# A change to a kernel

A Trainium2 kernel in raw Bass. Each change is traced through the code before it is run; then its result is given, and at the end why.

## The inputs

From the reference program:

~~~python
D_MODEL = 1024
BATCH = 1
SEQ = 512
DEPTH = 2
CHUNK = 64
N_MIXERS = 4
HEAD_DIM = 64
ROT_DIM = HEAD_DIM // 4
ROPE_THETA = 500000.0
NORM_EPS = 1e-6
QBLK = 128
NEG_INF = -1e30
A_HEADS = D_MODEL // HEAD_DIM
A_KV_HEADS = 4
WINDOW = 128
WIN_CHUNKS = WINDOW // CHUNK
B_HEADS = D_MODEL // (2 * HEAD_DIM)
C_HEADS = D_MODEL // HEAD_DIM
C_LOOKBACK = 8
MAX_REL = 256
D_HEADS = D_MODEL // HEAD_DIM
D_KV_HEADS = 4
IDX_HEADS = 8
IDX_DIM = 64
TOPK_MAX = 256
D_FF = 2816
CONV_W = 3
A_IN = (A_HEADS + 2 * A_KV_HEADS) * HEAD_DIM
B_IN = 3 * B_HEADS * 2 * HEAD_DIM
C_IN = 3 * C_HEADS * HEAD_DIM
D_IN = (D_HEADS + 2 * D_KV_HEADS) * HEAD_DIM + IDX_HEADS * IDX_DIM + IDX_DIM + IDX_HEADS
kernel_name = 'hybrid_chunk_causal_interleaved_trunk'
_drawn_inputs = setup_inputs
def setup_inputs(seed: int = 0) -> dict:
    key = jax.random.key(seed)
    ks = iter(jax.random.split(key, 32))
    f32 = jnp.float32
    def w(shape, fan_in):
        return jax.random.normal(next(ks), shape, f32) * fan_in ** -0.5
    def gain(shape):
        return 1.0 + 0.02 * jax.random.normal(next(ks), shape, f32)
    def small(shape, sc):
        return sc * jax.random.normal(next(ks), shape, f32)
    na, nb, nc, nd = (_n_layers_of(i) for i in range(N_MIXERS))
    x = jax.random.normal(next(ks), (BATCH, SEQ, D_MODEL), f32)
    offset = jax.random.randint(next(ks), (BATCH, 1), 0, 4096, dtype=jnp.int32)
    positions = (offset + jnp.arange(SEQ, dtype=jnp.int32)[None, :]).astype(jnp.int32)
    return {
        'x': x,
        'positions': positions,
        'attn_norm': gain((DEPTH, D_MODEL)),
        'ffn_norm': gain((DEPTH, D_MODEL)),
        'ffn_w_up': w((DEPTH, D_MODEL, 2 * D_FF), D_MODEL),
        'ffn_conv_w': w((DEPTH, CONV_W, D_FF), CONV_W),
        'ffn_conv_b': small((DEPTH, D_FF), 0.02),
        'ffn_w_down': w((DEPTH, D_FF, D_MODEL), D_FF),
        'a_w_in': w((na, D_MODEL, A_IN), D_MODEL),
        'a_sinks': small((na, A_HEADS), 0.5),
        'a_w_out': w((na, A_HEADS * HEAD_DIM, D_MODEL), A_HEADS * HEAD_DIM),
        'b_w_in': w((nb, D_MODEL, B_IN), D_MODEL),
        'b_lam_q1': small((nb, HEAD_DIM), 0.1),
        'b_lam_k1': small((nb, HEAD_DIM), 0.1),
        'b_lam_q2': small((nb, HEAD_DIM), 0.1),
        'b_lam_k2': small((nb, HEAD_DIM), 0.1),
        'b_subln': gain((nb, 2 * HEAD_DIM)),
        'b_w_out': w((nb, B_HEADS * 2 * HEAD_DIM, D_MODEL), B_HEADS * 2 * HEAD_DIM),
        'c_w_in': w((nc, D_MODEL, C_IN), D_MODEL),
        'c_rel_bias': small((nc, C_HEADS, 2 * MAX_REL + 1), 0.1),
        'c_w_out': w((nc, C_HEADS * HEAD_DIM, D_MODEL), C_HEADS * HEAD_DIM),
        'd_w_in': w((nd, D_MODEL, D_IN), D_MODEL),
        'd_idx_knorm': gain((nd, IDX_DIM)),
        'd_w_out': w((nd, D_HEADS * HEAD_DIM, D_MODEL), D_HEADS * HEAD_DIM),
        'final_norm': gain((D_MODEL,)),
    }
def setup_inputs(seed=0):
    import zlib
    import numpy as np
    out = dict(_drawn_inputs(seed))
    spreads = {}
    factors = {'attn_norm': 2.726,
     'ffn_conv_b': 3.625,
     'a_sinks': 64.0,
     'b_lam_q2': 190.151,
     'b_subln': 49.122,
     'final_norm': 23.215}
    for name, (base, spread) in spreads.items():
        noise = np.random.default_rng([zlib.crc32(name.encode()), seed]).standard_normal(out[name].shape)
        drawn = base * np.exp(spread * noise) if base else spread * noise
        out[name] = __import__('jax').numpy.asarray(drawn.astype(out[name].dtype))
    for name, factor in factors.items():
        out[name] = (out[name] * factor).astype(out[name].dtype)
    return out
~~~

## The kernel

This version passes the check below. Parts that the changes do not touch are left out, as marked.

~~~python
from contextlib import ExitStack
from itertools import chain
import math
import concourse.bass as bass
from concourse import mybir
P = 128
T = 512
NT = T // P
D = 1024
KC = D // P
HD = 64
UW = 384
F = 2816
FB = F // P
# ... lines 15 to 17 left out
SCALE = HD ** -0.5
# ... lines 19 to 24 left out
UA, UB = 4, 8
FIRST_BACK = 3
OUT_BLOCKS = ((3, 3), (0, 3), (6, 2))
OUT_SLOT = (0, 1, 1)
OB = len(OUT_BLOCKS)
# ... lines 30 to 35 stand in the diff
        ("attnB", UB, KC * UW, 3, 4), ("outB", OB, None, 1, 4),
# ... lines 37 to 48 stand in the diff
F32 = mybir.dt.float32
F32R = mybir.dt.float32r
BF16 = mybir.dt.bfloat16
I32 = mybir.dt.int32
class Chain:
    def __init__(self, eng, sem):
        self.eng, self.sem, self.base, self.k = eng, sem, 0, 0
    def link(self, ins):
        ins.then_inc(self.sem, 1)
        self.k += 1
        self.eng.wait_ge(self.sem, self.base + self.k)
# ... lines 60 to 62 left out
    def enter(self, r, per, at=0):
        self.start, self.per = self.base + self.k - per * at, per
        self.base, self.k = r * per + self.start, 0
    def leave(self, turns):
        assert self.k == self.per, (self.k, self.per)
        self.base, self.k = self.start + self.per * turns, 0
def trunk(nc, x, positions, attn_norm, ffn_norm, ffn_w_up, ffn_conv_w, ffn_conv_b, ffn_w_down,
# ... lines 70 to 72 left out
    with ctx:
        def sb(name, shape, dt=F32, stack=ctx):
            return stack.enter_context(nc.sbuf_tensor(name, shape, dt))
        def sem(name):
            return ctx.enter_context(nc.semaphore(name))
# ... lines 78 to 84 stand in the diff
        with ExitStack() as st:
            h_hi = sb("h_hi", [P, KC, T], F32R, st)
        x_rows = sb("x_rows", [P, KC, T])
        h_lo = sb("h_lo", [P, KC, T], F32R)
        w_hi = sb("w_hi", [P, 2, KC * UW], F32R)
# ... lines 90 to 95 stand in the diff
        vecs = sb("vecs", [P, 240])
        vecT = vecs[:, 0:2 * R_ALL].rearrange("p (l r) -> p l r", l=2)
# ... lines 98 to 129 left out
        with ExitStack() as st:
            u_all = sb("u_all", [P, FB, T], F32, st)
# ... lines 132 to 143 stand in the diff
            vrow = sb("vrow", [P, 2, P], F32, st)
            pos_i = sb("pos_i", [NT, P], I32, st)
# ... lines 146 to 150 left out
            turns = sb("turns", [P, NT, HALF], F32, st)
            angneg = sb("angneg", [P, NT, HALF], F32, st)
# ... lines 153 to 158 stand in the diff
        LAST_MS = 4
        SQUARES_AT = (0, 3)
# ... lines 161 to 170 left out
        raw_landed = [sem("raw_landed0"), sem("raw_landed1")]
        hi_done = sem("hi_done")
        lo_done = sem("lo_done")
# ... lines 174 to 195 left out
        sslo_done = sem("sslo_done")
# ... lines 197 to 219 left out
        olo_done = sem("olo_done")
# ... lines 221 to 228 left out
        up_done = sem("up_done")
        conv_done = sem("conv_done")
        silu_done = sem("silu_done")
        u_done = sem("u_done")
        uhi_done = sem("uhi_done")
        ulo_done = sem("ulo_done")
# ... lines 235 to 240 stand in the diff
        y_ln = sem("y_ln")
        y_root = sem("y_root")
# ... lines 243 to 252 left out
        def first_x(kc, t=None):
# ... lines 254 to 287 left out
        def shifted(kept, tensor, u, half):
            rows = slice(half * HD, (half + 1) * HD)
# ... lines 290 to 293 left out
        block = ctx.enter_context(nc.Block())
        def first(ph):
            return PHASES[ph][0]
# ... lines 297 to 302 stand in the diff
        def out_block(dc):
            for b, (dc0, n) in enumerate(OUT_BLOCKS):
# ... lines 305 to 310 left out
        def part_done(ph, i, c=None):
            n = parts(ph)
            return i * n + (PHASES[ph][6] + (n if c is None else c + 1))
# ... lines 314 to 317 left out
        def in_turn(ph):
            return (1, 0) if ph == "down0" else range(parts(ph))
# ... lines 320 to 326 left out
        LAST = {"A": UA - 1, "B": UB - 1}
        def fill_no(kind, u, c):
# ... lines 329 to 336 stand in the diff
                eng.wait_ge(proj_done, i * NT + (NT * (UNIT0[ph[4]] + 1)))
# ... lines 338 to 344 stand in the diff
                eng.wait_ge(down_used, i + ((FB - 1) * l + 1))
        @block.sync
        def _(sp):
# ... lines 348 to 350 left out
            def load_attn(ph, s, i, chunks, signal):
                w, qw, kvw = (a_w_in, 256, 64) if ph == "attnA" else (b_w_in, P, P)
                wv = w[0].rearrange("(k p) n -> p k n", p=P)
                rv = raw[:, s, :].rearrange("p (k n) -> p k n", k=KC)
                sp.dma_start(rv[:, chunks, 0:qw], wv[:, chunks, bass.ds(i * qw, qw)]).then_inc(signal, 16)
                for side in range(2):
                    at = qw + side * kvw
                    sp.dma_start(rv[:, chunks, at:at + kvw],
                                 wv[:, chunks, bass.ds(i * kvw + (D if side == 0 else v_at(ph)), kvw)])\
                      .then_inc(signal, 16)
            def load(ph, s, turn, wait):
# ... lines 362 to 367 stand in the diff
                if ph[:4] == "attn":
                    load_attn(ph, s, i, slice(0, KC), raw_landed[s])
                elif ph[:3] == "out":
                    w = a_w_out if ph == "outA" else b_w_out
                    wv = w[0].rearrange("(k p) n -> p k n", p=P)
                    dc0, n = OUT_BLOCKS[s + turn]
                    rv = raw[:, s, 0:cols(ph, s + turn)].rearrange("p (k n) -> p k n", k=KC)
                    sp.dma_start(rv, wv[:, :, bass.ds(dc0 * P, n * P)])\
                      .then_inc(raw_landed[s], 16)
                elif ph[:2] == "up":
                    wv = ffn_w_up[int(ph[2])].rearrange("(k p) n -> p k n", p=P)
                    rv = raw[:, s, 0:cols(ph)].rearrange("p (k g n) -> p k g n", k=KC, g=2)
                    for g in range(2):
                        sp.dma_start(rv[:, :, g, :], wv[:, :, bass.ds(i * P + g * F, P)])\
                          .then_inc(raw_landed[s], 16)
                else:
# ... lines 384 to 389 stand in the diff
                n = CONVW * FB
                sp.dma_start(vrow[R_CONVW:R_CONVW + n, l, :],
# ... lines 392 to 408 left out
            sp.dma_start(vrow[R_SUBLN:R_SUBLN + 1, 1, :], b_subln).then_inc(vec_landed, 16)
            sp.dma_start(sink_in[:, :], a_sinks.partition_broadcast(P)).then_inc(sink_landed, 16)
            for i, v in enumerate((b_lam_q1, b_lam_k1, b_lam_q2, b_lam_k2)):
                sp.dma_start(lam[:, i, :], v.partition_broadcast(P)).then_inc(lam_landed, 16)
            for ph in ORDER:
# ... lines 414 to 426 stand in the diff
                            load(ph, s, r, "own")
            ov = out.rearrange("b (t p) d -> p (b t) d", p=P)
            half = D // 2
# ... lines 430 to 438 left out
        def _(pool):
# ... lines 440 to 445 left out
            pool.memset(ones_d, 1.0 / D).then_inc(const_done, 1)
            pool.memset(eps[:, :], EPS).then_inc(const_done, 1)
            pool.wait_ge(const_done, CONSTS)
# ... lines 449 to 454 stand in the diff
                pe.matmul(out_, a_lo, b_hi, start=start, stop=False)
                pe.matmul(out_, a_hi, b_lo, start=False, stop=False)
                return pe.matmul(out_, a_hi, b_hi, start=False, stop=stop)
# ... lines 458 to 856 left out
            def out_projection(l):
                pe.wait_ge(olo_done, NT * UA + UB * l)
                ph = ("outA", "outB")[l]
                for dc in range(KC):
# ... lines 861 to 863 left out
                    for c in range(parts(ph)):
                        n = KC // parts(ph)
                        rows = range(max(ahead, c * n), (c + 1) * n)
                        if rows:
                            pe.wait_ge(lo_done, part_done(ph, out_block(dc)[0], c))
                            out_products(l, dc, rows)
            ahead_b = stream_b()
            start_unit0("A")
            for u in range(UA - 2):
# ... lines 873 to 879 stand in the diff
                    if not is_first:
                        pe.wait_ge(u_done, r * 2 + (FB * l + s - 1))
                    wh = w_hi[:, s, 0:cols(ph)].rearrange("p (k g n) -> p k g n", k=KC, g=2)
                    wl = w_lo[:, s, 0:cols(ph)].rearrange("p (k g n) -> p k g n", k=KC, g=2)
# ... lines 884 to 890 stand in the diff
                            pe.wait_ge(hlo_done, KC * norm + kc + 1)
                        if is_first and s == 1 and g == 0 and kc == SQUARES_AT[l]:
                            mean_square(norm)
# ... lines 894 to 907 stand in the diff
                begun = set()
                for s, bank in order:
                    dc = turned(bank)
                    part = dc * parts(ph) // KC
                    if (s, part) not in begun:
                        pe.wait_ge(lo_done, part_done(ph, r * 2 + s, turn_of(ph, r * 2 + s, part)))
# ... lines 914 to 921 stand in the diff
                                stop=(is_last and s == 1))
                    if is_last and s == 1:
# ... lines 924 to 931 left out
            def down_tok_pair(r, is_first, is_last):
                ph = "down1"
                if is_first:
                    order = [(0, 2), (0, 3), (0, 0), (0, 1)] + [(1, t) for t in range(NT)]
                elif is_last:
                    order = [(0, 0), (0, 1), (1, 0), (0, 2), (1, 1), (1, 2)]
                else:
                    order = [(s, t) for s in range(2) for t in range(NT)]
                order = [(s, t, h) for s, t in order for h in range(2)]
# ... lines 941 to 946 stand in the diff
                for s, t, h in order:
                    if (s, h) not in begun:
                        pe.wait_ge(lo_done, part_done(ph, r * 2 + s, h))
# ... lines 950 to 957 stand in the diff
                                w_hi[:, s, c], w_lo[:, s, c],
                                start=(is_first and s == 0 and t < TURNED), stop=(is_last and s == 1))
                    if is_last and s == 1:
                        ins.then_inc(down_done, 1)
                    elif (s, t, h) == [x for x in order if x[0] == s][-1]:
# ... lines 963 to 970 stand in the diff
                        down_pair(l, r, False, False)
# ... lines 972 to 987 left out
        def _(act):
            def high(ph, s, turn, used=None, c=0, wait=None):
                if c >= parts(ph):
                    return
                n = cols(ph, s + turn if ph[:3] == "out" else 0) // parts(ph)
                at = slice(c * n, (c + 1) * n)
                first = c == (1 if ph == "down0" else 0)
                if used is not None and first:
                    wait_used(act, *used)
                if first if wait is None else wait:
                    act.wait_ge(raw_landed[s], landed(ph, s, turn) if isinstance(turn, int)
                                else turn * (16 * PHASES[ph][3]) + landed(ph, s, 0))
                act.activation(w_hi[:, s, at], raw[:, s, at], ACT.Copy).then_inc(hi_done, 1)
# ... lines 1001 to 1008 left out
            def high_whole(ph, b):
                for c in in_turn(following(ph, b)):
                    high_after(ph, b, c)
# ... lines 1012 to 1233 left out
            def after_out(l):
# ... lines 1235 to 1243 left out
                high_after(ph, 2)
                act.wait_ge(ss_done, KC * norm)
# ... lines 1246 to 1271 stand in the diff
                    for s in range(2):
                        wait_used(act, down, r * 2 + s)
# ... lines 1274 to 1405 left out
        def _(dve):
            own = Chain(dve, dve_self)
            def low_w(ph, s, i, c=0):
                if c >= parts(ph):
                    return
                n = cols(ph, i if ph[:3] == "out" else 0) // parts(ph)
                at = slice(c * n, (c + 1) * n)
                dve.wait_ge(hi_done, part_done(ph, i, turn_of(ph, i, c)))
                dve.tensor_tensor(w_lo[:, s, at], raw[:, s, at], w_hi[:, s, at].bitcast(F32),
                                  ALU.subtract).then_inc(lo_done, 1)
# ... lines 1416 to 1422 left out
            def low_whole(ph, b):
                for c in in_turn(following(ph, b)):
                    low_after(ph, b, c)
# ... lines 1426 to 1462 left out
            def low_qk(kind, u, c):
                dve.wait_ge(thi_done, fill_no(kind, u, c))
                src = ps[:, qk_bank(kind, u, c), :]
                if kind == "A" and c == 2:
                    for e in range(2):
                        rows = slice(e * HD, (e + 1) * HD)
                        ins = dve.tensor_tensor(keys_by_parity(kz_lo[rows, e, :]), src[rows, :]
# ... lines 1470 to 1473 left out
                elif kind == "A":
                    ins = dve.tensor_tensor(head_queries(qt_lo)[:, :, c, :], src.rearrange("p (g q) -> p g q", g=2 * NT),
                                            head_queries(qt_hi)[:, :, c, :].bitcast(F32), ALU.subtract)
                else:
                    ins = dve.tensor_tensor(qt_lo[:, c, :], src, qt_hi[:, c, :].bitcast(F32), ALU.subtract)
# ... lines 1479 to 1613 left out
            def low_out_a(u, t):
                dve.wait_ge(ohi_done, NT * u + t + 1)
                for e in range(2):
                    dst, src = outputs_a(ot_lo, u, t, e)
                    ins = dve.tensor_tensor(dst, src, outputs_a(ot_hi, u, t, e)[0].bitcast(F32),
# ... lines 1619 to 1753 left out
            def low_u(l, s, f):
                dve.wait_ge(uhi_done, f + (FB * l + 1))
                dve.tensor_tensor(u_lo[:, s, :], u_all[:, bass.ds(f, 1), :].rearrange("p a b -> p (a b)"),
                                  u_hi[:, s, :].bitcast(F32), ALU.subtract).then_inc(ulo_done, 1)
            def gate(l, s, f):
# ... lines 1759 to 1765 stand in the diff
                                                  in1=c[:, 1:], op0=ALU.mult, op1=ALU.add))
                dve.scalar_tensor_tensor(out=c[:, 2:], in0=a[:, 0:T - 2], scalar=w(R_CONVW),
                                         in1=c[:, 2:], op0=ALU.mult, op1=ALU.add).then_inc(conv_done, 1)
                dve.wait_ge(conv_done, f + (FB * l + 1))
                own.link(dve.tensor_tensor(a, ps[:, 2 * s + 1, :], rstd[:, :], ALU.mult))
                dve.wait_ge(silu_done, f + (FB * l + 1))
                dve.tensor_tensor(u_all[:, bass.ds(f, 1), :].rearrange("p a b -> p (a b)"), gated[:, s, :],
                                  a, ALU.mult).then_inc(u_done, 1)
            def turn_x(n):
                for k in range(2 * n, 2 * n + 2):
# ... lines 1776 to 1799 stand in the diff
                        for c in in_turn(down):
                            low_w(down, s, r * 2 + (s + 2), c)
# ... lines 1802 to 1965 left out
~~~

## The check

Each version is built for the chip and then run in the instruction-level simulator with its race detector on. The run must end, and the outputs must be finite and agree with the reference within bounds. A version can fail by a data race, a semaphore race, a deadlock, NaN or inf, wrong values, a read of memory that it has not written, or a refusal by the build. The simulator fills memory that was never written with NaN and refuses most reads of bytes that still belong to an earlier tile.

## Change 1, to the kernel above

~~~diff
--- before.py
+++ after.py
@@ -30,6 +30,7 @@
 PHASES = {}
 _first = _parts = 0
 _landed = (0, 0)
+PLAIN = (14, 6)
 for _name, _n, _cols, _dmas, _cut in (
         ("attnA", UA, KC * UW, 3, 4), ("outA", OB, None, 1, 4),
         ("up0", FB, KC * 2 * P, 2, 1), ("down0", FB, D, 1, 2),
@@ -37,12 +38,20 @@
         ("up1", FB, KC * 2 * P, 2, 1), ("down1", FB, D, 1, 2)):
     PHASES[_name] = (_first, _n, _cols, _dmas, _landed, _cut, _parts)
     _first += _n
-    _landed = tuple(_landed[_s] + 16 * _dmas * ((_n + _s) // 2) for _s in range(2))
-    _parts += _cut * _n
+    _plain = PLAIN[int(_name[2])] if _name[:2] == "up" else _n
+    _landed = tuple(_landed[_s] + 16 * _dmas * ((_plain + _s) // 2) + 48 * ((_n - _plain) // 2) for _s in range(2))
+    _parts += _cut * _plain
 ORDER = list(PHASES)
 R_CONVW, R_CONVB, R_ATTN, R_FFN, R_SUBLN, R_ALL = 0, 66, 88, 96, 104, 105
 CONSTS = 1 + HALF + 2
 TURNED = 2
+HK = KC // 2
+HT = T // 2
+QC = HK * P
+HALF_D = D // 2
+OPERANDS = ("B11", "B21", "B22", "T2", "T1", "T3", "T4")
+NEGATED = ("T1", "T2")
+SUM_COLS = 1024
 ALU = mybir.AluOpType
 ACT = mybir.ActivationFunctionType
 AX = mybir.AxisListType
@@ -78,7 +87,6 @@
         ident = sb("ident", [P, P])
         ones_r = sb("ones_r", [P, P], F32R)
         ones_d = ones_r[:, :].bitcast(F32)
-        spare = sb("spare", [P, 3 * P], BF16)
         nb = sb("nb", [P, NT, 4])
         sd = sb("sd", [P, NT, 4])
         y_ss, y_bias, y_rstd = nb[:, :, 0:2], sd[:, 0, :], sd[:, 1, :]
@@ -90,6 +98,8 @@
         w_lo = sb("w_lo", [P, 2, KC * UW], F32R)
         xT = sb("xT", [P, KC, T])
         raw = sb("raw", [P, 2, KC * UW])
+        with ExitStack() as st:
+            b21_ops = sb("b21_ops", [P, 2, 2 * T], F32R, st)
         htmp = sb("htmp", [P, 2, T])
         sq = sb("sq", [P, 2, T])
         rstd = sb("rstd", [P, T])
@@ -132,12 +142,20 @@
             u_align = sb("u_align", [P, 64], F32, st)
             u_hi = sb("u_hi", [P, 2, T], F32R, st)
             u_lo = sb("u_lo", [P, 2, T], F32R, st)
+            with ExitStack() as st_n:
+                conv_first = sb("conv_first", [P, T], F32, st_n)
+                s4_hi = sb("s4_hi", [P, QC], F32R, st_n)
+                gated_first = sb("gated_first", [P, T], F32, st_n)
+                s4_lo = sb("s4_lo", [P, QC], F32R, st_n)
             conv = sb("conv", [P, 2, T], F32, st)
             gated = sb("gated", [P, 2, T], F32, st)
             normed = sb("normed", [P, 2, T], F32, st)
-            ssacc = sb("ssacc", [P, T], F32, st)
-            ss_hi = sb("ss_hi", [P, T], F32R, st)
-            ss_lo = sb("ss_lo", [P, T], F32R, st)
+            with ExitStack() as st_n:
+                ssacc = sb("ssacc", [P, T], F32, st_n)
+                ss_hi = sb("ss_hi", [P, T], F32R, st_n)
+                ss_lo = sb("ss_lo", [P, T], F32R, st_n)
+            b22_ops = sb("b22_ops", [P, 2, HK * HT], F32R, st)
+            s4_raw = sb("s4_raw", [P, QC], F32, st)
         with ExitStack() as st:
             x_tok = sb("x_tok", [P, NT, D], F32, st)
             grow = sb("grow", [KC, P], F32, st)
@@ -153,6 +171,28 @@
             lam = sb("lam", [P, 4, HD], F32, st)
             sink_in = sb("sink_in", [P, UA * 4], F32, st)
             angcos = sb("angcos", [P, NT, HALF], F32, st)
+        w_sums = [nc.dram_tensor(f"w_sums{l}", (4 * HALF_D, (FB - PLAIN[l]) * P), F32) for l in range(2)]
+        def quarter(ap):
+            return ap.rearrange("p (k t) -> p k t", k=HK)
+        def pair_of(tensor, n):
+            return tensor[:, 2 * n:2 * n + 2, :].rearrange("p k t -> p (k t)")
+        op_hi = {"B11": pair_of(u_hi, 0), "B21": b21_ops[:, 0, :], "B22": b22_ops[:, 0, :]}
+        op_lo = {"B11": pair_of(u_lo, 0), "B21": b21_ops[:, 1, :], "B22": b22_ops[:, 1, :]}
+        for n, o in enumerate(OPERANDS[3:]):
+            op_hi[o], op_lo[o] = pair_of(h_hi, n), pair_of(h_lo, n)
+        op_hi = {o: quarter(a) for o, a in op_hi.items()}
+        op_lo = {o: quarter(a) for o, a in op_lo.items()}
+        hn = u_all[:, FB - KC:FB, :]
+        def hn_block(i, j):
+            return hn[:, i * HK:(i + 1) * HK, j * HT:(j + 1) * HT]
+        SOURCE = {"B11": (0, 0), "B12": (0, 1), "B21": (1, 0), "B22": (1, 1),
+                  "T1": (0, 0), "T3": (0, 1), "T2": (1, 1), "T4": (1, 0)}
+        def op_source(o):
+            return hn_block(*SOURCE[o])
+        def halves(ap):
+            return ap.rearrange("p (h t) -> p h t", h=2)
+        normed_parts = normed[:, :, :].rearrange("p a (h t) -> p (a h) t", h=2)
+        m1_kept, u2_kept = normed_parts[:, 2, :], normed_parts[:, 3, :]
         ps = ctx.enter_context(nc.psum_tensor("ps", [P, 8, T], F32))
         PJ, TB, OBK = (0, 1), 6, 7
         OUT_BANKS = (3, 2, 5, 0, 1, TB, 4, OBK)
@@ -235,6 +275,23 @@
         down_used = sem("down_used")
         down_done = sem("down_done")
         x_turned = sem("x_turned")
+        sum_landed = sem("sum_landed")
+        s4_landed = sem("s4_landed")
+        hn_done = sem("hn_done")
+        t_sum = sem("t_sum")
+        h_left = sem("h_left")
+        ophi_done = sem("ophi_done")
+        oplo_done = sem("oplo_done")
+        whi_done = sem("whi_done")
+        wlo_done = sem("wlo_done")
+        s4hi_done = sem("s4hi_done")
+        s4lo_done = sem("s4lo_done")
+        first_product = sem("first_product")
+        products_done = sem("products_done")
+        m1_out = sem("m1_out")
+        c22_done = sem("c22_done")
+        c12_done = sem("c12_done")
+        c0_done = sem("c0_done")
         x_added = sem("x_added")
         y_sq = sem("y_sq")
         y_based = sem("y_based")
@@ -297,6 +354,9 @@
         def n_blocks(ph):
             return PHASES[ph][1]
         def landed(ph, s, turn):
+            if ph[:2] == "up" and turn >= PLAIN[int(ph[2])] // 2:
+                plain = PLAIN[int(ph[2])] // 2
+                return PHASES[ph][4][s] + 32 * plain + 48 * (turn - plain + 1)
             return PHASES[ph][4][s] + 16 * PHASES[ph][3] * (turn + 1)
         def cols(ph, i=0):
             return KC * P * OUT_BLOCKS[i][1] if ph[:3] == "out" else PHASES[ph][2]
@@ -329,8 +389,17 @@
             return u * QFILLS[kind] + (FILL0[kind] + c + 1)
         def tile_no(kind, u, t):
             return u * NT + (NT * UNIT0[kind] + t + 1)
+        def nth(l, f):
+            return f + ((FB - PLAIN[0] if l else 0) - PLAIN[l] + 1)
+        def is_block(f, *blocks):
+            return isinstance(f, int) and f in blocks
+        def classical(l, f):
+            return f + (PLAIN[0] * l + 1)
         def layer(ph):
             return 0 if first(ph) < first("attnB") else 1
+        def sums_in(l):
+            blocks = [HALF_D // P * (FB - PLAIN[m]) * P // SUM_COLS for m in range(l + 1)]
+            return sum(blocks) * 8 * 16
         def wait_used(eng, ph, i):
             l = layer(ph)
             if ph[:4] == "attn":
@@ -338,7 +407,7 @@
             elif ph[:3] == "out":
                 eng.wait_ge(oproj_done, KC * l + sum(OUT_BLOCKS[i]))
             elif ph[:2] == "up":
-                eng.wait_ge(up_done, i + (FB * l + 1))
+                eng.wait_ge(up_done, classical(l, i))
             elif isinstance(i, int) and i == FB - 1:
                 eng.wait_ge(down_done, KC * (l + 1))
             else:
@@ -362,6 +431,8 @@
                 i = 2 * turn + s
                 if wait == "own":
                     sp.wait_ge(lo_done, part_done(ph, 1 if ph[:3] == "out" else i - 2))
+                elif wait == "before" and ph[:4] == "down":
+                    sp.wait_ge(wlo_done, 2 * nth(layer(ph), FB - 2 + s))
                 elif wait == "before":
                     q = ORDER[ORDER.index(ph) - 1]
                     sp.wait_ge(lo_done, part_done(q, n_blocks(q) - 2 + s))
@@ -384,6 +455,34 @@
                     wv = ffn_w_down[int(ph[4])].rearrange("(f p) n -> p f n", p=P)
                     sp.dma_start(raw[:, s, 0:D], wv[:, bass.ds(i, 1), :])\
                       .then_inc(raw_landed[s], 16)
+            def load_fourth(l, f):
+                if not is_block(f, PLAIN[l]):
+                    sp.wait_ge(s4lo_done, nth(l, f) - 1)
+                elif l:
+                    sp.wait_ge(s4lo_done, FB - PLAIN[0])
+                if is_block(f, PLAIN[l]):
+                    sp.wait_ge(sslo_done, l + 1)
+                sv = w_sums[l].rearrange("(q k p) n -> p (q k) n", p=P, k=HK)
+                at = f * P - PLAIN[l] * P
+                sp.dma_start(s4_raw[:, :].rearrange("p (k n) -> p k n", k=HK),
+                             sv[:, 3 * HK:4 * HK, bass.ds(at, P)]).then_inc(s4_landed, 16)
+            def load_seven(l, s, f):
+                if is_block(f, PLAIN[l], PLAIN[l] + 1):
+                    sp.wait_ge(lo_done, part_done(f"up{l}", f - 2))
+                    sp.wait_ge(sum_landed, sums_in(l))
+                else:
+                    sp.wait_ge(wlo_done, nth(l, f) * 2 - 4)
+                wv = ffn_w_up[l].rearrange("(k p) n -> p k n", p=P)
+                sv = w_sums[l].rearrange("(q k p) n -> p (q k) n", p=P, k=HK)
+                rv = raw[:, s, :].rearrange("p (k n) -> p k n", n=P)
+                sp.dma_start(rv[:, 0:HK, :], wv[:, HK:KC, bass.ds(f * P + F, P)]).then_inc(raw_landed[s], 16)
+                sp.dma_start(rv[:, HK:HK + KC, :], wv[:, :, bass.ds(f * P, P)]).then_inc(raw_landed[s], 16)
+                sp.dma_start(rv[:, HK + KC:, :], sv[:, 0:3 * HK, bass.ds(f * P - PLAIN[l] * P, P)])\
+                  .then_inc(raw_landed[s], 16)
+                if is_block(f, PLAIN[l]):
+                    load_fourth(l, f)
+                elif not is_block(f, PLAIN[l] + 1):
+                    load_fourth(l, f - 1)
             def v_at(ph):
                 return D + 256 if ph == "attnA" else 2 * D
             def vectors(l):
@@ -414,13 +513,24 @@
                 for s in range(2):
                     if ph != ORDER[0]:
                         load(ph, s, 0, "before")
-                if ph == "up1":
-                    sp.wait_ge(olo_done, NT * UA + UB)
+                if ph == "down1":
+                    sp.wait_ge(products_done, nth(1, FB - 1))
                     sp.dma_start(gain_end.rearrange("p a b -> p (a b)"), final_norm.partition_broadcast(P))\
                       .then_inc(gain_end_landed, 16)
                 if n_blocks(ph) <= 4:
                     for s in range(2) if ph[:3] != "out" else (1,):
                         load(ph, s, 1, "own")
+                elif ph[:2] == "up":
+                    l = layer(ph)
+                    with sp.Fori(1, PLAIN[l] // 2) as r:
+                        for s in range(2):
+                            load(ph, s, r, "own")
+                    for s in range(2):
+                        load_seven(l, s, PLAIN[l] + s)
+                    with sp.Fori(PLAIN[l] // 2 + 1, FB // 2) as r:
+                        for s in range(2):
+                            load_seven(l, s, r * 2 + s)
+                    load_fourth(l, FB - 1)
                 else:
                     with sp.Fori(1, n_blocks(ph) // 2) as r:
                         for s in range(2):
@@ -449,6 +559,30 @@
             for tensor in (kz_hi, kz_lo):
                 for e in range(2):
                     pool.memset(tensor[(1 - e) * HD:(2 - e) * HD, e, :].bitcast(F32), 0.0).then_inc(kz_done, 1)
+            def weight_sums(l, rows, c, done):
+                wv, sums = ffn_w_up[l], w_sums[l]
+                a, gate = PLAIN[l] * P + c, PLAIN[l] * P + c + F
+                def part(half, at):
+                    return wv[half * HALF_D + rows:half * HALF_D + rows + P, at:at + SUM_COLS]
+                s1, s3, s2, s4 = (sums[q * HALF_D + rows:q * HALF_D + rows + P, c:c + SUM_COLS] for q in range(4))
+                pool.dma_start(s1, part(1, gate)).then_inc(sum_landed, 16)
+                pool.dma_start(s3, part(0, a)).then_inc(sum_landed, 16)
+                pool.dma_start(s2, part(0, a)).then_inc(sum_landed, 16)
+                pool.dma_start(s4, part(1, a)).then_inc(sum_landed, 16)
+                pool.wait_ge(sum_landed, done + 4 * 16)
+                pool.dma_start(s1, part(0, gate), accum_op=ALU.add).then_inc(sum_landed, 16)
+                pool.dma_start(s3, part(0, gate), accum_op=ALU.add).then_inc(sum_landed, 16)
+                pool.wait_ge(sum_landed, done + 6 * 16)
+                pool.dma_start(s2, s1, accum_op=ALU.add).then_inc(sum_landed, 16)
+                pool.wait_ge(sum_landed, done + 7 * 16)
+                pool.dma_start(s4, s2, accum_op=ALU.add).then_inc(sum_landed, 16)
+                pool.wait_ge(sum_landed, done + 8 * 16)
+            done = 0
+            for l in range(2):
+                for c in range(0, (FB - PLAIN[l]) * P, SUM_COLS):
+                    for rows in range(0, HALF_D, P):
+                        weight_sums(l, rows, c, done)
+                        done += 8 * 16
         @block.tensor
         def _(pe):
             def hi_lo(out_, a_hi, a_lo, b_hi, b_lo, start, stop):
@@ -873,7 +1007,7 @@
                 unit_a(u)
             unit_a_before_last(UA - 2)
             unit_a_last(UA - 1)
-            def up_pair(l, r, is_first):
+            def up_pair(l, r, is_first, is_last=False):
                 ph, norm = f"up{l}", NORM["F0"] if l == 0 else NORM["F1"]
                 for s in range(2):
                     pe.wait_ge(lo_done, part_done(ph, r * 2 + s))
@@ -884,7 +1018,7 @@
                     if is_first:
                         pe.wait_ge(x_ready, KC * norm + 5)
                     order = [(g, kc) for g in range(2) for kc in range(KC)]
-                    if is_first and s == 0:
+                    if (is_first and s == 0) or (is_last and s == 1):
                         order.sort(key=lambda x: x[1])
                     for g, kc in order:
                         if is_first and s == 0 and g == 0:
@@ -894,14 +1028,41 @@
                         ins = hi_lo(ps[:, 2 * s + g, :], wh[:, kc, g, :], wl[:, kc, g, :],
                                     h_hi[:, kc, :], h_lo[:, kc, :], start=(kc == 0),
                                     stop=(kc == KC - 1))
+                        if is_last and s == 1 and g == 1 and kc in (1, 3, 5):
+                            ins.then_inc(h_left, 1)
                     ins.then_inc(up_done, 1)
+            def product(l, f, bank, half, w_high, w_low, o):
+                if is_block(f, PLAIN[l]):
+                    pe.wait_ge(oplo_done, len(OPERANDS) * l + OPERANDS.index(o) + 1)
+                out_ = ps[:, bank, half * HT:(half + 1) * HT]
+                for kc in range(HK):
+                    c = slice(kc * P, (kc + 1) * P)
+                    ins = hi_lo(out_, w_high[:, c], w_low[:, c], op_hi[o][:, kc, :], op_lo[o][:, kc, :],
+                                start=(kc == 0), stop=(kc == HK - 1))
+                return ins
+            def seven_products(l, s, f):
+                pe.wait_ge(wlo_done, nth(l, f) * 2)
+                if is_block(f, PLAIN[l] + 1):
+                    pe.wait_ge(u_done, FB * l + PLAIN[l])
+                elif not is_block(f, PLAIN[l]):
+                    pe.wait_ge(c12_done, nth(l, f) - 2)
+                at = 4 - 4 * s
+                def part(n):
+                    return w_hi[:, s, n * QC:(n + 1) * QC], w_lo[:, s, n * QC:(n + 1) * QC]
+                product(l, f, at, 0, *part(1), "B11").then_inc(first_product, 1)
+                product(l, f, at + 1, 0, *part(2), "B21")
+                product(l, f, at + 1, 1, *part(5), "T2")
+                product(l, f, at + 2, 1, *part(3), "T1")
+                product(l, f, at, 1, *part(4), "T3")
+                product(l, f, at + 2, 0, *part(0), "T4")
+                pe.wait_ge(s4lo_done, nth(l, f))
+                product(l, f, at + 3, 0, s4_hi[:, :], s4_lo[:, :], "B22").then_inc(products_done, 1)
             def down_pair(l, r, is_first, is_last):
                 ph = f"down{l}"
                 order = [(s, dc) for s in range(2) for dc in range(KC)]
                 if is_first:
                     h = KC // 2
-                    order = [(0, dc) for dc in [*range(h, KC), 0, 1]] + [(1, dc) for dc in range(h, KC)] + \
-                            [(0, 2), (0, 3)] + [(1, dc) for dc in range(h)]
+                    order = [(s, dc) for s in range(2) for dc in [*range(h, KC), *range(h)]]
                 if is_last:
                     h = KC // 2
                     order = order[:h] + [(1 - k, dc + h * k) for dc in range(h) for k in range(2)] + order[-h:]
@@ -914,8 +1075,8 @@
                         if not begun & {(s, 0), (s, 1)}:
                             pe.wait_ge(ulo_done, r * 2 + (FB * l + s + 1))
                         begun.add((s, part))
-                    if is_first and s == 0 and bank in (0, 2):
-                        pe.wait_ge(u_done, FB * (l + 1) - (1 if bank == 0 else 0))
+                    if is_first and s == 0 and bank in (0, KC // 2):
+                        pe.wait_ge(c12_done, nth(l, FB - 1 if bank == 0 else FB - 2))
                     c = slice(dc * P, (dc + 1) * P)
                     ins = hi_lo(ps[:, bank, :], w_hi[:, s, c], w_lo[:, s, c],
                                 u_hi[:, s, :], u_lo[:, s, :], start=(is_first and s == 0),
@@ -941,6 +1102,7 @@
                 if is_last:
                     order += [(s, NT - 1, h) for h in range(2) for s in range(2)]
                 if is_first:
+                    pe.wait_ge(c12_done, nth(1, FB - 2))
                     seed(2)
                     seed(3)
                 begun = set()
@@ -950,8 +1112,8 @@
                         if not begun & {(s, 0), (s, 1)}:
                             pe.wait_ge(ulo_done, r * 2 + (FB + s + 1))
                         begun.add((s, h))
-                    if is_first and s == 0 and t < 2 and h == 0:
-                        pe.wait_ge(u_done, 2 * FB - 1 + t)
+                    if is_first and s == 0 and t == 0 and h == 0:
+                        pe.wait_ge(c12_done, nth(1, FB - 1))
                     tok = slice(t * P, (t + 1) * P)
                     c = slice(h * T, (h + 1) * T)
                     ins = hi_lo(ps[:, 2 * t + h, :], u_hi[:, s, tok], u_lo[:, s, tok],
@@ -963,8 +1125,14 @@
                         ins.then_inc(down_used, 1)
             def feed_forward(l):
                 up_pair(l, 0, True)
-                with pe.Fori(1, FB // 2) as r:
+                with pe.Fori(1, PLAIN[l] // 2 - 1) as r:
                     up_pair(l, r, False)
+                up_pair(l, PLAIN[l] // 2 - 1, False, True)
+                for s in range(2):
+                    seven_products(l, s, PLAIN[l] + s)
+                with pe.Fori(PLAIN[l] // 2 + 1, FB // 2) as r:
+                    for s in range(2):
+                        seven_products(l, s, r * 2 + s)
                 if l == 0:
                     down_pair(l, 0, True, False)
                     with pe.Fori(1, FB // 2 - 1) as r:
@@ -1246,26 +1414,110 @@
                 act.activation(ss_hi[:, :], ssacc[:, :], ACT.Copy).then_inc(sshi_done, 1)
                 rsqrt(norm, rstd[:, :], ps[:, TB, :])
             def high_u(l, s, f):
+                if is_block(f, 0):
+                    act.wait_ge(first_product, nth(l, FB - 1))
                 act.wait_ge(u_done, f + (FB * l + 1))
                 act.activation(u_hi[:, s, :], u_all[:, bass.ds(f, 1), :], ACT.Copy).then_inc(uhi_done, 1)
             def silu(l, s, f):
                 act.wait_ge(conv_done, f + (FB * l + 1))
                 act.activation(gated[:, s, :], conv[:, s, :], ACT.Silu).then_inc(silu_done, 1)
+            def op_high(l, o):
+                if o[0] == "T":
+                    act.wait_ge(t_sum, 4 * l + 4)
+                    n = ("T2", "T1", "T3", "T4").index(o)
+                    if n == 3:
+                        act.wait_ge(up_done, classical(l, PLAIN[l] - 1))
+                    else:
+                        act.wait_ge(h_left, 3 * l + n + 1)
+                else:
+                    act.wait_ge(hn_done, KC * (l + 1))
+                act.activation(op_hi[o], op_source(o), ACT.Copy, scale=-1.0 if o in NEGATED else 1.0)\
+                   .then_inc(ophi_done, 1)
+            def seven_high(l, s, f):
+                if is_block(f, PLAIN[l], PLAIN[l] + 1):
+                    act.wait_ge(up_done, classical(l, f - 2))
+                    act.wait_ge(raw_landed[s], landed(f"up{l}", s, (f - s) // 2))
+                else:
+                    act.wait_ge(products_done, nth(l, f) - 2)
+                    act.wait_ge(raw_landed[s], landed(f"up{l}", s, (f - s) // 2) if isinstance(f, int)
+                                else f * 24 + (landed(f"up{l}", s, PLAIN[l] // 2) - 24 * (PLAIN[l] + s)))
+                act.activation(w_hi[:, s, :], raw[:, s, :], ACT.Copy).then_inc(whi_done, 1)
+            def fourth_high(l, f):
+                act.wait_ge(s4_landed, nth(l, f) * 16)
+                if is_block(f, PLAIN[l]):
+                    act.wait_ge(u_done, FB * l + PLAIN[l])
+                else:
+                    act.wait_ge(products_done, nth(l, f) - 1)
+                act.activation(s4_hi[:, :], s4_raw[:, :], ACT.Copy).then_inc(s4hi_done, 1)
+            def m1_from(l, s, f):
+                act.wait_ge(first_product, nth(l, f))
+                if is_block(f, PLAIN[l]):
+                    act.wait_ge(u_done, FB * l + PLAIN[l])
+                else:
+                    act.wait_ge(c12_done, nth(l, f) - 1)
+                act.activation(m1_kept, ps[:, 4 - 4 * s, 0:HT], ACT.Copy).then_inc(m1_out, 1)
+            def first_tap(l, f):
+                act.wait_ge(c12_done, nth(l, f))
+                act.wait_ge(u_done, f + FB * l)
+                act.activation(conv[:, 0, :], normed[:, 0, :], ACT.Identity,
+                               bias=vecT[:, l, bass.ds(f + R_CONVB, 1)],
+                               scale=vecT[:, l, bass.ds(f + (R_CONVW + 2 * FB), 1)]).then_inc(c0_done, 1)
+            def silu_in_place(l, f):
+                act.wait_ge(conv_done, f + (FB * l + 1))
+                act.activation(conv[:, 0, :], conv[:, 0, :], ACT.Silu).then_inc(silu_done, 1)
+            def down_high(l, s):
+                act.wait_ge(products_done, nth(l, FB - 2 + s))
+                for c in in_turn(f"down{l}"):
+                    high(f"down{l}", s, 0, None, c)
             def feed_forward(l):
                 up, down = f"up{l}", f"down{l}"
                 act.preload_act_table_set("silu_and_others")
-                with act.Fori(0, FB // 2 - 1) as r:
+                p = PLAIN[l]
+                def block(f, s):
+                    high(up, s, (f - s) // 2 + 1, (up, f))
+                    silu(l, s, f)
+                with act.Fori(0, p // 2 - 3) as r:
                     for s in range(2):
                         high(up, s, r + 1, (up, r * 2 + s))
                         silu(l, s, r * 2 + s)
-                for s in range(2):
-                    high_whole(up, FB - 2 + s)
-                    if l == 0 and s == 1:
-                        high_u(l, s, s)
-                        silu(l, s, FB - 2 + s)
-                    else:
-                        silu(l, s, FB - 2 + s)
-                        high_u(l, s, s)
+                block(p - 6, 0)
+                block(p - 5, 1)
+                op_high(l, "B11")
+                block(p - 4, 0)
+                op_high(l, "B21")
+                op_high(l, "B22")
+                block(p - 3, 1)
+                seven_high(l, 0, p)
+                silu(l, 0, p - 2)
+                op_high(l, "T2")
+                op_high(l, "T1")
+                op_high(l, "T3")
+                op_high(l, "T4")
+                seven_high(l, 1, p + 1)
+                silu(l, 1, p - 1)
+                fourth_high(l, p)
+                m1_from(l, 0, p)
+                def seven(s, f):
+                    fourth_high(l, f)
+                    seven_high(l, 1 - s, f + 1)
+                    first_tap(l, f - 1)
+                    m1_from(l, s, f)
+                    silu_in_place(l, f - 1)
+                seven(1, p + 1)
+                seven(0, p + 2)
+                with act.Fori(p // 2 + 1, FB // 2 - 1) as r:
+                    for f in range(1, 3):
+                        seven(f % 2, r * 2 + f)
+                fourth_high(l, FB - 1)
+                down_high(l, 0)
+                first_tap(l, FB - 2)
+                m1_from(l, 1, FB - 1)
+                high_u(l, 0, 0)
+                high_u(l, 1, 1)
+                silu_in_place(l, FB - 2)
+                down_high(l, 1)
+                first_tap(l, FB - 1)
+                silu_in_place(l, FB - 1)
                 if l == 1:
                     act.preload_act_table_set("natural_log_exp_and_others")
                 with act.Fori(0, FB // 2 - 1) as r:
@@ -1759,7 +2011,7 @@
                 def w(row):
                     return vecT[:, l, bass.ds(f + row, 1)]
                 a, c = normed[:, s, :], conv[:, s, :]
-                dve.wait_ge(up_done, f + (FB * l + 1))
+                dve.wait_ge(up_done, classical(l, f))
                 own.link(dve.tensor_tensor(a, ps[:, 2 * s, :], rstd[:, :], ALU.mult))
                 own.link(dve.tensor_scalar(c, a, w(R_CONVW + 2 * FB), w(R_CONVB), ALU.mult, ALU.add))
                 own.link(dve.scalar_tensor_tensor(out=c[:, 1:], in0=a[:, 0:T - 1], scalar=w(R_CONVW + FB),
@@ -1776,24 +2028,131 @@
                     a, c = slice(k // 4 * 32, k // 4 * 32 + 32), slice(k % 4 * 32, k % 4 * 32 + 32)
                     dve.transpose(out=x_turn[c, 0:TURNED, :, a], in_=xT_tiles[a, 0:TURNED, :, c])\
                        .then_inc(x_turned, 1)
+            def normed_h(l, chunks):
+                for kc in chunks:
+                    dve.scalar_tensor_tensor(out=hn[:, kc, :], in0=xT[:, kc, :],
+                                             scalar=vecT[:, l, R_FFN + kc:R_FFN + kc + 1], in1=rstd[:, :],
+                                             op0=ALU.mult, op1=ALU.mult).then_inc(hn_done, 1)
+            def t_source(l, n, o, plus, minus):
+                if n == 0:
+                    dve.wait_ge(oplo_done, len(OPERANDS) * l + 3)
+                else:
+                    dve.wait_ge(t_sum, 4 * l + n)
+                dve.tensor_tensor(op_source(o), op_source(plus), op_source(minus), ALU.subtract).then_inc(t_sum, 1)
+            def op_low(l, o):
+                dve.wait_ge(ophi_done, len(OPERANDS) * l + OPERANDS.index(o) + 1)
+                if o[0] == "T":
+                    n = ("T2", "T1", "T3", "T4").index(o)
+                    if n == 3:
+                        dve.wait_ge(up_done, classical(l, PLAIN[l] - 1))
+                    else:
+                        dve.wait_ge(h_left, 3 * l + n + 1)
+                dve.scalar_tensor_tensor(out=op_lo[o], in0=op_source(o), scalar=-1.0 if o in NEGATED else 1.0,
+                                         in1=op_hi[o].bitcast(F32), op0=ALU.mult, op1=ALU.subtract)\
+                   .then_inc(oplo_done, 1)
+            def seven_low(l, s, f, half):
+                n = 3 * QC
+                at = slice(half * n, (half + 1) * n)
+                dve.wait_ge(whi_done, nth(l, f))
+                dve.tensor_tensor(w_lo[:, s, at], raw[:, s, at], w_hi[:, s, at].bitcast(F32), ALU.subtract)\
+                   .then_inc(wlo_done, 1)
+            def fourth_low(l, f):
+                dve.wait_ge(s4hi_done, nth(l, f))
+                dve.tensor_tensor(s4_lo[:, :], s4_raw[:, :], s4_hi[:, :].bitcast(F32), ALU.subtract)\
+                   .then_inc(s4lo_done, 1)
+            def outputs(l, s, f):
+                at = 4 - 4 * s
+                dve.wait_ge(products_done, nth(l, f))
+                dve.wait_ge(m1_out, nth(l, f))
+                own.link(dve.tensor_tensor(normed_parts[:, 0:4:3, :], halves(ps[:, at + 1, :]),
+                                           m1_kept.unsqueeze(1).broadcast_to((P, 2, HT)), ALU.add))
+                own.link(dve.tensor_tensor(m1_kept, ps[:, at, HT:T], u2_kept, ALU.add))
+                dve.tensor_tensor(halves(gated[:, 0, :]), halves(ps[:, at + 2, :]),
+                                  m1_kept.unsqueeze(1).broadcast_to((P, 2, HT)), ALU.add).then_inc(c22_done, 1)
+                own.link(dve.tensor_tensor(u2_kept, ps[:, at + 3, 0:HT], u2_kept, ALU.add))
+                dve.tensor_tensor(normed[:, 0, HT:T], ps[:, at + 2, HT:T], u2_kept, ALU.add).then_inc(c12_done, 1)
+            def taps(l, f):
+                def w(row):
+                    return vecT[:, l, bass.ds(f + row, 1)]
+                a, c = normed[:, 0, :], conv[:, 0, :]
+                dve.wait_ge(c0_done, nth(l, f))
+                own.link(dve.scalar_tensor_tensor(out=c[:, 1:], in0=a[:, 0:T - 1], scalar=w(R_CONVW + FB),
+                                                  in1=c[:, 1:], op0=ALU.mult, op1=ALU.add))
+                dve.scalar_tensor_tensor(out=c[:, 2:], in0=a[:, 0:T - 2], scalar=w(R_CONVW),
+                                         in1=c[:, 2:], op0=ALU.mult, op1=ALU.add).then_inc(conv_done, 1)
+            def gated_u(l, f):
+                dve.wait_ge(c22_done, nth(l, f))
+                dve.wait_ge(silu_done, f + (FB * l + 1))
+                dve.scalar_tensor_tensor(out=u_all[:, bass.ds(f, 1), :].rearrange("p a b -> p (a b)"),
+                                         in0=gated[:, 0, :], scalar=-1.0, in1=conv[:, 0, :], op0=ALU.mult,
+                                         op1=ALU.mult).then_inc(u_done, 1)
+            def down_low(l, s):
+                for c in in_turn(f"down{l}"):
+                    low_w(f"down{l}", s, s, c)
             def feed_forward(l):
                 up, down = f"up{l}", f"down{l}"
                 dve.wait_ge(rstd_done, (NORM["F0"] if l == 0 else NORM["F1"]) + 1)
-                with dve.Fori(0, FB // 2 - 1) as r:
-                    own.enter(r, 8)
-                    for s in range(2):
-                        gate(l, s, r * 2 + s)
-                        low_w(up, s, r * 2 + (s + 2))
+                p = PLAIN[l]
+                if p > 6:
+                    with dve.Fori(0, p // 2 - 3) as r:
+                        own.enter(r, 8)
+                        for s in range(2):
+                            gate(l, s, r * 2 + s)
+                            low_w(up, s, r * 2 + (s + 2))
+                    own.leave(p // 2 - 3)
+                gate(l, 0, p - 6)
+                low_w(up, 0, p - 4)
+                normed_h(l, range(HK))
+                gate(l, 1, p - 5)
+                low_w(up, 1, p - 3)
+                normed_h(l, range(HK, KC))
+                op_low(l, "B11")
+                gate(l, 0, p - 4)
+                low_w(up, 0, p - 2)
+                op_low(l, "B21")
+                op_low(l, "B22")
+                t_source(l, 0, "T1", "B12", "B11")
+                gate(l, 1, p - 3)
+                low_w(up, 1, p - 1)
+                t_source(l, 1, "T3", "B22", "B12")
+                t_source(l, 2, "T2", "B22", "T1")
+                t_source(l, 3, "T4", "T2", "B21")
+                gate(l, 0, p - 2)
+                seven_low(l, 0, p, 0)
+                seven_low(l, 0, p, 1)
+                op_low(l, "T2")
+                op_low(l, "T1")
+                op_low(l, "T3")
+                op_low(l, "T4")
+                gate(l, 1, p - 1)
+                fourth_low(l, p)
+                seven_low(l, 1, p + 1, 0)
+                seven_low(l, 1, p + 1, 1)
+                def seven(s, f):
+                    outputs(l, 1 - s, f - 1)
+                    fourth_low(l, f)
+                    seven_low(l, 1 - s, f + 1, 0)
+                    taps(l, f - 1)
+                    seven_low(l, 1 - s, f + 1, 1)
+                    gated_u(l, f - 1)
+                seven(1, p + 1)
+                seven(0, p + 2)
+                with dve.Fori(p // 2 + 1, FB // 2 - 1) as r:
+                    own.enter(r, 8, p // 2 + 1)
+                    for f in range(1, 3):
+                        seven(f % 2, r * 2 + f)
                 own.leave(FB // 2 - 1)
-                for s in range(2):
-                    if l == 0 and s == 1:
-                        low_whole(up, FB - 2 + s)
-                        low_u(l, s, s)
-                        gate(l, s, FB - 2 + s)
-                    else:
-                        gate(l, s, FB - 2 + s)
-                        low_whole(up, FB - 2 + s)
-                        low_u(l, s, s)
+                outputs(l, 0, FB - 2)
+                fourth_low(l, FB - 1)
+                down_low(l, 0)
+                taps(l, FB - 2)
+                low_u(l, 0, 0)
+                gated_u(l, FB - 2)
+                outputs(l, 1, FB - 1)
+                low_u(l, 1, 1)
+                down_low(l, 1)
+                taps(l, FB - 1)
+                gated_u(l, FB - 1)
                 def low_pair(r):
                     for s in range(2):
                         low_u(l, s, r * 2 + (s + 2))
~~~

### Trace

1. The diff, in order.
 - Constants: `PLAIN = (14, 6)`, `_landed` and `_parts` recounted, `OPERANDS`, `NEGATED`, `SUM_COLS`.
 - Buffers: `spare` goes. `b21_ops` overlays `htmp`/`sq`, `s4_hi`/`s4_lo` overlay `conv[:,1]`/`gated[:,1]`, `b22_ops` overlays `ssacc`/`ss_hi`/`ss_lo`, and `s4_raw` is new.
 - DRAM `w_sums`; views `op_hi`, `op_lo`, `hn` (u_all blocks 14..21), `m1_kept`, `u2_kept`; 17 semaphores.
 - Helpers: `landed`, `nth`, `classical`, `sums_in`, `wait_used`.
 - SP: `load_seven`, `load_fourth`, a moved `gain_end` load. Pool: `weight_sums`.
 - PE: `h_left`, `product`, `seven_products` (banks 4-7 for s=0, 0-3 for s=1), new down waits.
 - ACT: operand and weight splits, `m1_from`, `first_tap`, in-place silu. DVE: `normed_h`, `t_source`, `op_low`, `outputs`, `taps`, `gated_u`.

2. Are the weight sums right and ordered? Four plain DMAs, then `pool.wait_ge(sum_landed, done + 4 * 16)`; nothing else is in flight, so 64 means all four. Two accumulates, a wait for 6*16, then s2 and s4 one at a time. Layer 0 makes 4 calls, 512; layer 1 adds 8, 1536. `sums_in` gives 4*8*128//1024 = 4, so 512, and 12*128 = 1536. Accumulating DMAs are issued from Pool, as the Trainium skill on DMA requires. Closed.

3. Is the algebra right? s1 = A21+A22, s3 = A11+A21, s2 = A11+s1, s4 = A12+s2. With the "a" rows negated this is Winograd's form: the banks hold -M1 (`at`, half 0), -M7 (`at`, half 1), -M2 and -M6 (`at+1`), +M4 and -M5 (`at+2`), -M3 (`at+3`), given negated T1 and T2. `outputs` forms C11 in normed half 0, -U2, -U3, then M4-U3 = -C21 and -M5-U3 = -C22 in `gated`, and C12 in normed half 1. `gated_u` multiplies by -1.0. The in-place T chain writes T1 over B11, T3 over B12, T2 over B22, T4 over B21, each after its last reader. `t_source` starts after `oplo_done` 3. Values close.

4. Do the counters agree? `nth(0,14)` = 1, `nth(0,21)` = 8, `nth(1,6)` = 9, `nth(1,21)` = 24. `classical(1,0)` = 15, after 14 plain blocks. For l=0, raw_landed gains 32*7 + 48*4 per slot; the symbolic form adds 24*2 = 48 per turn. `wlo_done` rises 2 per block; load_seven(p+2) waits for 2, which is block p. The chain has 3 links in `outputs` and 1 in `taps`, twice per trip, matching `own.enter(r, 8, p // 2 + 1)`. Closed.

5. Can the fourth slice deadlock? SP issues fourth(p) with seven(p), skips at p+1, then issues fourth(p+1) after the seven(p+2) loads. Those need wlo 2, already given by `seven_low(l, 0, p, ...)`. ACT `fourth_high(p+1)` needs products_done(p), PE needs s4lo(p), and DVE runs `fourth_low(l, p)` before it waits in outputs(p). The last slice comes from `load_fourth(l, FB - 1)`. No cycle.

6. Do the overlays hold? b21_ops is 8192 bytes, and htmp plus sq are 4096 each. fourth_high(p) waits `u_done` = FB*l + p, so gate p-1 is finished with conv[:,1]. b22_ops starts after rstd_done, when ss_hi and ss_lo were consumed. The new T2, T1 and T3 operands in h_hi wait for `h_left` at kc 1, 3, 5, and T4 for `up_done`, while the last plain block is sorted by kc. u_hi is overwritten only after `first_product` of block 21, the last reader of B11. Closed. A space total cannot be formed, because buffers are left out.

7. Are reused PSUM banks free before PE writes? Block p+1 waits for u_done p, later blocks for `c12_done` nth-2, and down waits for c12 of blocks 20 and 21 on banks 4-7 and 0-3. `start` in one half of a bank clears bits and not data, and the groups within each bank run one after another, so accumulation survives.

8. Is any bank read while PE still writes it? PE issues, for bank `at`:
`product(l, f, at, 0, *part(1), "B11").then_inc(first_product, 1)`
and later `product(l, f, at, 1, *part(4), "T3")`. Between them stand B21, T2 and T1 in other banks. ACT in `m1_from` waits `act.wait_ge(first_product, nth(l, f))` and then copies `ps[:, 4 - 4 * s, 0:HT]`, the same bank, all partitions. `m1_out` is waited only by DVE in `outputs`. PE never waits for it before T3.

9. Does some other wait order them? First trip, f=14, l=0: T3 waits for oplo_done 6. ACT reaches `m1_from(l, 0, p)` only after op_high T4, seven_high(15), silu(13) and fourth_high(14), so T3 may precede, overlap or follow the read. Middle trip, f=17, s=1, bank 0: PE waits for wlo_done 8, c12_done 2 and later s4lo_done 4. ACT waits for first_product 4 and c12_done 3. c12_done 3 comes from outputs(16), which can finish while PE is anywhere in block 17. Last trip, f=21: ACT runs `down_high(l, 0)` and `first_tap` before m1_from, again with no edge to T3. The s4lo wait stands after T3. DVE's `outputs` waits for products_done, so only the ACT read is exposed.

10. Does it matter that the columns differ (0:256 against 256:512)? The Trainium skill on PSUM says that a TensorE write and a ScalarE read in one bank × quadrant collide even at disjoint columns, and that the guard must be by bank. Each half is 1024 bytes of one 2 KiB bank. It is a PSUM bank conflict that nothing orders, repeated in every seven-product block.

11. Other places. ACT opens `with act.Fori(0, p // 2 - 3)`, which is (0, 0) for layer 1, while DVE guards the same loop with `if p > 6`. A zero-trip loop is right if the builder tests first; its behaviour is not shown, so it carries little weight. `ACT.Copy` with scale -1.0 affects only T1 and T2, and `op_low` forms the residual with the same sign. `outputs` gives each DVE instruction one PSUM input.

12. Weighing. Algebra, counts, overlays and deadlock paths close. The open fault is the ScalarE read of M1 beside the PE write of T3 in the same bank, unordered in both layers and met first at block 14 of layer 0. The bytes are disjoint, so a detector that looked only at bytes would let it by. The forecast is a data race of the bank-conflict kind.

Verdict before the run: it fails with a data race (chance of passing: 42 in 100).

### Result

The version was refused by the build.

~~~text
AssertionError: dma_start(accum_op=add): each DMA descriptor would accumulate 8192 source elements, over the DGE compute engine's limit of 2048 (NEURON_ISA_TPB_DMA_MAX_CCE_ELEMENT); on TRN2 such a descriptor aborts, hangs or returns wrong sums. Pass max_dma_last_dim=8192 (bytes) or smaller to split the rows.
  line 2322, in kernel: trunk(nc, *args)
  line 548, in trunk: @block.gpsimd
  line 584, in _: weight_sums(l, rows, c, done)
  line 576, in weight_sums: pool.dma_start(s2, s1, accum_op=ALU.add).then_inc(sum_landed, 16)
~~~

## Trying a fix

The build refuses `pool.dma_start(s2, s1, accum_op=ALU.add)`: one descriptor would accumulate 8192 source elements, and the limit is 2048. The change's `PLAIN = (14, 6)` makes `w_sums[0]` (22 - 14) * 128 = 1024 columns wide, which equals `SUM_COLS`. Its slices `s1` and `s2` are therefore whole rows, 128 * 1024 = 131072 adjacent elements on both sides. Likely these rows are merged and cut into 16 pieces, and 131072 / 16 is 8192. The two accumulates before it read rows of the wider `ffn_w_up`, which stay 1024 elements apiece. `s4` from `s2` has the same slip in the next statement but one. Layer 1 is 2048 columns wide, so its slices are not adjacent. A repair must bound each descriptor: 8192 bytes is 2048 float32 elements. Setting this on the two transfers within `w_sums` leaves addresses and semaphore counts alone, whereas a smaller `SUM_COLS` would add transfers.

~~~diff
--- before.py
+++ after.py
@@ -574,7 +574,7 @@
                 pool.dma_start(s3, part(0, gate), accum_op=ALU.add).then_inc(sum_landed, 16)
                 pool.wait_ge(sum_landed, done + 6 * 16)
-                pool.dma_start(s2, s1, accum_op=ALU.add).then_inc(sum_landed, 16)
+                pool.dma_start(s2, s1, accum_op=ALU.add, max_dma_last_dim=8192).then_inc(sum_landed, 16)
                 pool.wait_ge(sum_landed, done + 7 * 16)
-                pool.dma_start(s4, s2, accum_op=ALU.add).then_inc(sum_landed, 16)
+                pool.dma_start(s4, s2, accum_op=ALU.add, max_dma_last_dim=8192).then_inc(sum_landed, 16)
                 pool.wait_ge(sum_landed, done + 8 * 16)
             done = 0
~~~

Both merged transfers are cut to at most 2048 elements per descriptor, which the limit admits; each still raises `sum_landed` by 16, so 512 and 1536 stand. No buffer grows. The refusal came before any run, so later faults may have been hidden: the zero-trip `act.Fori` of layer 1, and above all the read of M1 in `m1_from` beside the write of T3 in the same bank, which nothing orders. That last one weighs heavily if the detector goes by bank. Chance of passing: 50 in 100.

The patched version was refused by the build.

~~~text
AssertionError: Invalid bounds: 0, -1
  line 2322, in kernel: trunk(nc, *args)
  line 1155, in trunk: @block.scalar
  line 1638, in _: feed_forward(1)
  line 1479, in feed_forward: with act.Fori(0, p // 2 - 3) as r:
~~~

### A second try, on top of the first

The first fault is gone: the build is past both accumulates, and one that it hid now shows. For layer 1, `PLAIN[1]` is 6, so `with act.Fori(0, p // 2 - 3) as r:` runs from 0 to 0; its last index is -1, hence "Invalid bounds: 0, -1". Step 11 named this loop but gave it little weight. The twin loop in DVE stands under `if p > 6`; ACT needs the same guard. The other printed loops have trips, among them PE (1, 2), SP (1, 3), and (4, 10) in ACT and DVE. The patch also closes the fault of steps 8 to 10: T3 is written to the bank that `m1_from` reads. PE must wait for `m1_out` of the same block before T3; a wait at the block's end would come too late.

~~~diff
--- before.py
+++ after.py
@@ -1054,4 +1054,5 @@
                 product(l, f, at + 1, 1, *part(5), "T2")
                 product(l, f, at + 2, 1, *part(3), "T1")
+                pe.wait_ge(m1_out, nth(l, f))
                 product(l, f, at, 1, *part(4), "T3")
                 product(l, f, at + 2, 0, *part(0), "T4")
@@ -1477,8 +1478,9 @@
                     high(up, s, (f - s) // 2 + 1, (up, f))
                     silu(l, s, f)
-                with act.Fori(0, p // 2 - 3) as r:
-                    for s in range(2):
-                        high(up, s, r + 1, (up, r * 2 + s))
-                        silu(l, s, r * 2 + s)
+                if p > 6:
+                    with act.Fori(0, p // 2 - 3) as r:
+                        for s in range(2):
+                            high(up, s, r + 1, (up, r * 2 + s))
+                            silu(l, s, r * 2 + s)
                 block(p - 6, 0)
                 block(p - 5, 1)
~~~

Layer 1 opens no empty loop, and its six plain blocks are all written out after it. The new wait asks for count 1 at block 14 and 24 at the last block. Before `m1_from` of a block, ACT waits only for products of earlier blocks, landed weights and DVE work that does not need this T3, so no cycle forms. DVE and the run itself are still untried: left-out lines, a semaphore race or wrong values may yet show. Chance of passing: 66 in 100.

The patched version passed the check.

The run confirms that the last patch passes the check; it was not run on a chip. The guard on the empty loop cures the refusal for the check and takes nothing from the change. The added wait for `m1_out` matches steps 8 to 10, but no run reported that conflict or tested the wait alone, so it is not proven. It gives up the overlap of ACT's M1 copy with T3 and the PE work after it.

## Why change 1 failed

The deciding rule is a size limit on each accumulating descriptor. The message gives it, and the Trainium skill on DMA prints the same limit for trn2. Before the change `weight_sums` did not exist, so these lines issued no accumulating DMA that could break it.

The second refusal has its own rule: the bounds of a `Fori` must hold at least one trip when the kernel is built. Before the change ACT ran `act.Fori(0, FB // 2 - 1)`, which is (0, 10) for both layers.

On a chip. The build refuses this version, so no program exists and nothing reaches a chip.

The trace in hindsight. Step 2 went wrong. It let the accumulates pass after checking the issuing engine and the semaphore values, and never sized a descriptor. `PLAIN = (14, 6)`, `SUM_COLS = 1024` and the shape of `w_sums` were all printed.

Step 11 saw the (0, 0) loop of layer 1 in ACT and the `if p > 6` in DVE, but gave the difference little weight. It was the second refusal.

Steps 8 to 10 found a further fault by reading, an ACT read and a PE write of one bank with nothing to order them. No run shows it: the unpatched version and the first patched one were both stopped by the build, and the patched version already holds the wait. Ranking it first in step 12 was wrong, because a build refusal comes before any simulated race. The semaphore sums of step 2 and the counts of steps 4 and 9 recount correctly.

To carry over. When a change adds accumulating DMAs, work out for each one whether the rows of both sides merge into one contiguous run, and compare the resulting elements per descriptor with the 2048 limit. Do it for each layer's tensor width, since the rows of a slice as wide as its tensor are adjacent and can merge, while a narrower slice leaves gaps between its rows. Put each layer's constants into every loop bound as well, and treat a loop without a trip as a refusal, above all where a twin loop is guarded.
